# A change to a kernel

A Trainium2 kernel in raw Bass. Each change is traced through the code before it is run; then its result is given, and at the end why.

## The inputs

From the reference program:

~~~python
D_MODEL = 1024
BATCH = 1
SEQ = 512
DEPTH = 1
DEC_BATCH = 1
DEC_SEQ = 32
PAST_LEN = 512
CHUNK = 64
HEAD_DIM = 64
N_HEADS = D_MODEL // HEAD_DIM
N_KV_HEADS = 4
GROUP = N_HEADS // N_KV_HEADS
WINDOW = 128
N_BUCKETS = 32
MAX_DISTANCE = 128
CONV_WIDTH = 3
D_CONV = D_MODEL
N_GROUPS = 8
EXPERTS_PER_GROUP = 8
N_EXPERTS = N_GROUPS * EXPERTS_PER_GROUP
TOP_K_IN_GROUP = 2
D_EXPERT = 512
EXPERT_BLOCK = 128
RMS_EPS = 1e-6
Q_COLS = N_HEADS * HEAD_DIM
KV_COLS = N_KV_HEADS * HEAD_DIM
COL_SIZES = (Q_COLS, KV_COLS, KV_COLS, D_CONV, D_CONV, D_CONV, D_MODEL, D_MODEL)
SPLIT_POINTS = tuple(int(v) for v in np.cumsum(COL_SIZES)[:-1])
IN_COLS = sum(COL_SIZES)
kernel_name = "hybrid_swa_shortconv_hiermoe_stream_step"
_drawn_inputs = setup_inputs
def setup_inputs(seed: int = 0) -> dict:
    key = jax.random.key(seed)
    ks = jax.random.split(key, 26)
    f32 = jnp.float32
    L = DEPTH
    rows = min(WINDOW, PAST_LEN)
    def nrm(k, shape, scale):
        return jax.random.normal(k, shape, f32) * scale
    return {
        "x_prompt": nrm(ks[0], (BATCH, SEQ, D_MODEL), 1.0),
        "x_sample": nrm(ks[1], (DEC_BATCH, DEC_SEQ, D_MODEL), 1.0),
        "state_attn_k": nrm(ks[2], (L, DEC_BATCH, rows, N_KV_HEADS, HEAD_DIM), 1.0),
        "state_attn_v": nrm(ks[3], (L, DEC_BATCH, rows, N_KV_HEADS, HEAD_DIM), 1.0),
        "state_conv": nrm(ks[4], (L, DEC_BATCH, CONV_WIDTH - 1, D_CONV), 1.0),
        "c_prompt": nrm(ks[5], (BATCH, D_MODEL), 1.0),
        "c_sample": nrm(ks[6], (DEC_BATCH, D_MODEL), 1.0),
        "rel_bias": nrm(ks[7], (N_BUCKETS, N_HEADS), 0.5),
        "w_ada": nrm(ks[8], (L, D_MODEL, 6 * D_MODEL), D_MODEL ** -0.5),
        "b_ada": nrm(ks[9], (L, 6 * D_MODEL), 0.02),
        "norm1_w": 1.0 + nrm(ks[10], (L, D_MODEL), 0.05),
        "w_in": nrm(ks[11], (L, D_MODEL, IN_COLS), D_MODEL ** -0.5),
        "q_norm_w": 1.0 + nrm(ks[12], (L, HEAD_DIM), 0.05),
        "k_norm_w": 1.0 + nrm(ks[13], (L, HEAD_DIM), 0.05),
        "attn_sinks": nrm(ks[14], (L, N_HEADS), 1.0),
        "conv_w": nrm(ks[15], (L, CONV_WIDTH, D_CONV), CONV_WIDTH ** -0.5),
        "w_out": nrm(ks[16], (L, D_MODEL, D_MODEL), D_MODEL ** -0.5),
        "norm2_w": 1.0 + nrm(ks[17], (L, D_MODEL), 0.05),
        "w_router_group": nrm(ks[18], (L, D_MODEL, N_GROUPS), D_MODEL ** -0.5),
        "b_router_group": nrm(ks[19], (L, N_GROUPS), 0.01),
        "w_router_expert": nrm(ks[20], (L, N_GROUPS, D_MODEL, EXPERTS_PER_GROUP), D_MODEL ** -0.5),
        "b_router_expert": nrm(ks[21], (L, N_GROUPS, EXPERTS_PER_GROUP), 0.01),
        "w_gate": nrm(ks[22], (L, N_EXPERTS, D_MODEL, D_EXPERT), D_MODEL ** -0.5),
        "w_up": nrm(ks[23], (L, N_EXPERTS, D_MODEL, D_EXPERT), D_MODEL ** -0.5),
        "w_down": nrm(ks[24], (L, N_EXPERTS, D_EXPERT, D_MODEL), D_EXPERT ** -0.5),
    }
def setup_inputs(seed=0):
    import zlib
    import numpy as np
    out = dict(_drawn_inputs(seed))
    spreads = {}
    factors = {'q_norm_w': 8.0, 'attn_sinks': 15.204, 'b_router_group': 8.0, 'b_router_expert': 5.416}
    for name, (base, spread) in spreads.items():
        noise = np.random.default_rng([zlib.crc32(name.encode()), seed]).standard_normal(out[name].shape)
        drawn = base * np.exp(spread * noise) if base else spread * noise
        out[name] = jnp.asarray(drawn.astype(out[name].dtype))
    for name, factor in factors.items():
        out[name] = (out[name] * factor).astype(out[name].dtype)
    return out
~~~

## The kernel

This version passes the check below. Parts that the changes do not touch are left out, as marked.

~~~python
from contextlib import ExitStack
import concourse.bass as bass
from concourse import mybir
F32 = mybir.dt.float32
F32R = mybir.dt.float32r
BF16 = mybir.dt.bfloat16
F16 = mybir.dt.float16
U32 = mybir.dt.uint32
I32 = mybir.dt.int32
ALU = mybir.AluOpType
ACT = mybir.ActivationFunctionType
AX = mybir.AxisListType
P = 128
D = 1024
KT8 = D // P
SEQ = 512
DEC = 32
WIN = 128
HD = 64
NH = 16
NKV = 4
NG = 8
EPG = 8
NE = NG * EPG
DE = 512
EPS = 1e-6
PAD = 2
NT = PAD + SEQ + PAD + DEC
HALF = NT // 2
SAMP = PAD + SEQ + PAD
TILES = [(PAD + P * t, P, 0) for t in range(SEQ // P)] + [(SAMP, DEC, 1)]
NTT = len(TILES)
NTOK = SEQ + DEC
C_Q, C_K, C_V, C_B = 0, NH * HD, (NH + NKV) * HD, (NH + 2 * NKV) * HD
C_C, C_U, C_GA, C_GC = C_B + D, C_B + 2 * D, C_B + 3 * D, C_B + 4 * D
NJ = D // P
NREL = 384
MASKED = -1.0e30
CAP = 64
FORCED = 2
NSING = NE // 2
NDOUB = 16
NBLK = NSING + NDOUB
NBODY = NSING // 2
OOB = 2048.0
ORDER = (0, 1, 4, 2, 3)
O_EXP, O_SING, O_DOUB = 0, NE + NDOUB, NE + NDOUB + NBODY + 1
O_SUM = O_DOUB + NBODY + 1
O_FULL = O_SUM + 2
O_N = O_FULL + NSING + 1
R_N1, R_CW, R_ST, R_QN, R_KN, R_C, R_ALL = 0, 8, 32, 48, 49, 50, 66
class Chain:
    def __init__(self, eng, sem):
        self.eng, self.sem, self.base, self.n = eng, sem, 0, 0
    def __call__(self, ins):
        self.n += 1
        ins.then_inc(self.sem, 1)
        self.eng.wait_ge(self.sem, self.base + self.n)
    def enter(self, i, per):
        self.start, self.per = self.base + self.n, per
        self.base, self.n = self.start + i * per, 0
    def leave(self, iterations):
        assert self.n == self.per, self.n
        self.base, self.n = self.start + iterations * self.per, 0
def encoder_step(nc, ins, outs):
    g = ins
    y_p, y_s, nk_p, nv_p, ncv_p, nk_s, nv_s, ncv_s = outs
    with ExitStack() as ctx:
        def sb(name, shape, dt=F32):
            return ctx.enter_context(nc.sbuf_tensor(name, shape, dt))
        def rounded(name, places):
            with ExitStack() as inner:
                at, tensors = 0, []
                for i, (off, n) in enumerate(places):
                    if off > at:
                        inner.enter_context(nc.sbuf_tensor(f"{name}_gap{i}", [P, off - at], F32))
                    tensors.append(inner.enter_context(nc.sbuf_tensor(f"{name}_r{i}", [P, n], F32R)))
                    at = off + n
            return [t[:, :] for t in tensors]
        def sem(name):
            return ctx.enter_context(nc.semaphore(name))
        mod_dram = nc.dram_tensor("mod_dram", [2, 6 * D], F32)
        bias_dram = nc.dram_tensor("bias_dram", [NH, NREL], F32)
        biasq_dram = nc.dram_tensor("biasq_dram", [NH, P, 2 * P], F32)
        h2_dram = nc.dram_tensor("h2_dram", [NTOK, D], F32).ap()
        w_dram = nc.dram_tensor("w_dram", [2 * NTOK, 2], F32).ap()
        yc_dram = nc.dram_tensor("yc_dram", [2 * NTOK, D], F32).ap()
        KV_HI = (0, 4096)
        W_HI, H_HI, W_LO, W_LO2, W_HI2 = (4096, 4096), (8192, KT8 * NT), (16384, 4096), (20480, 2048), (22528, 2048)
        wkv_hi, w_hi4, h_hi, w_lo4, w_lo2, w_hi2 = rounded("ws", [KV_HI, W_HI, H_HI, W_LO, W_LO2, W_HI2])
        ws = sb("ws", [P, 6, 4096])
# ... lines 92 to 101 left out
        small = sb("small", [P, 160])
        dsti = sb("dsti", [P, NBLK + 2], U32)
        toki = sb("toki", [P, NBLK + 2], U32)
        held, held_at = sb("held", [P, 64]), [0]
        kvcur = sb("kvcur", [P, SEQ + WIN + DEC + 6 * HD])
        kcur = kvcur[:, 0:SEQ + WIN + DEC]
        vcur = kvcur[:, SEQ + WIN + DEC:].rearrange("p (t n) -> p t n", t=6)
        cur = sb("cur", [P, 4], U32)
        oinfo = sb("oinfo", [1, O_N], I32)
        wts = sb("wts", [P, NTT, 2, 2])
        wsl = sb("wsl", [P, 4])
        ARENA = 21024
        WV_AT = 12544
        h_lo, wv_place = rounded("arena", [(0, KT8 * NT), (WV_AT, 2048)])
        arena = sb("arena", [P, ARENA])
        def region(off, n):
            assert off + n <= ARENA
            return arena[:, off:off + n]
# ... lines 120 to 132 left out
        qraw, q2, rq, _, sga, sgc, tmpA, cbuf, cu, cv, tB = named
# ... lines 134 to 154 left out
        mflat = merged[:, :, :].rearrange("p k n -> p (k n)")
# ... lines 156 to 159 left out
        x1 = region(0, NTT * D).rearrange("p (t n) -> p t n", t=NTT)
# ... lines 161 to 169 left out
        ro = [0]
        def route(n):
            ro[0] += n
            return mflat[:, ro[0] - n:ro[0]]
        eo = [0]
        def early(n):
            eo[0] += n
            return kvcur[:, eo[0] - n:eo[0]]
# ... lines 178 to 217 left out
        obuf = route(O_N)
        stab = route(NBLK)
        iota128 = region(NTT * D + D, P)
        rowhot = region(NTT * D + D + P, NTT * P).bitcast(F16).rearrange("p (i n) -> p i n", i=2 * NTT)
        blkhot = region(NTT * D + D + P + NTT * P, NTT * NBLK).bitcast(F16).rearrange("p (i n) -> p i n", i=2 * NTT)
        assert ro[0] <= NJ * NT
        rb72 = small[:, 64:136]
        o = NTT * D
        wdoub = [mflat[:, 0:4096], region(o, 4096), region(o + 4096, 4096)]
        o += 8192
        xg = [region(o, D), region(o + D, D)]
        xT = [region(o + 2 * D, D).rearrange("p (k n) -> p k n", k=KT8), kvcur[:, 0:D].rearrange("p (k n) -> p k n", k=KT8)]
        yb = [region(o + 3 * D, D), region(o + 4 * D, D)]
        g2bc = region(o + 5 * D, 2 * D).rearrange("p (s n) -> p s n", s=2)
        hTm = region(o + 7 * D, DE).rearrange("p (k n) -> p k n", k=4)
        sg, hh_ = misc[:, 0:DE], misc[:, DE:2 * DE]
# ... lines 234 to 240 left out
        ps = ctx.enter_context(nc.psum_tensor("ps", [P, 8, 512], F32))
# ... lines 242 to 246 left out
        y_rows = [y_p[0, P * t:P * t + P, :] for t in range(4)] + [y_s[0]]
        mats = (wge, wue, wde)
        wi = [ws[:, 4 + i // 4, (i % 4) * 1024:(i % 4) * 1024 + 1024].rearrange("p (k n) -> p k n", k=KT8)
              for i in range(6)]
        def tiles(ap, n):
            return [ap[:, 1024 * i:1024 * i + 1024].rearrange("p (k n) -> p k n", k=KT8) for i in range(n)]
        wi_hi = tiles(w_hi4, 4) + tiles(w_hi2, 2)
# ... lines 254 to 260 left out
        WI_COL = [C_Q, C_C, C_U, C_GC, C_GA, C_B]
        def both(buf):
            return ps[:, 2 * buf:2 * buf + 2, 0:HALF]
        def halves(ap):
            return ap.rearrange("p (h n) -> p h n", h=2)
        rows_ld, state_ld, misc_ld = sem("rows_ld"), sem("state_ld"), sem("misc_ld")
        tile_ld = [sem(f"tile_ld{t}") for t in range(NTT)]
# ... lines 268 to 276 left out
        out_st, kout_st = sem("out_st"), sem("kout_st")
# ... lines 278 to 289 left out
        outT_rdy, wsl_ld, w_st = sem("outT_rdy"), [sem(f"wsl_ld{c}") for c in range(2)], sem("w_st")
# ... lines 291 to 298 left out
        slot_mm, table_rdy, oinfo_rdy = sem("slot_mm"), sem("table_rdy"), sem("oinfo_rdy")
        slot_used = [sem(f"slot_used{i}") for i in range(6)]
        doub_ld, doub_used = ([sem(f"doub_{n}{i}") for i in range(3)] for n in ("ld", "used"))
        items_mm, items_rdy = sem("items_mm"), sem("items_rdy")
        xg_ld = [sem(f"xg_ld{i}") for i in range(2)]
        mxT_mm, mxT_act, mxT_dve, silu_rdy, hm_rdy, hTm_mm, hTm_rdy, y_mid, y_dve, y_free, y_st = (
            [sem(f"{n}{c}") for c in "sd"] for n in ("mxT_mm", "mxT_act", "mxT_dve", "silu_rdy", "hm_rdy", "hTm_mm", "hTm_rdy",
                                                   "y_mid", "y_dve", "y_free", "y_st"))
        fin_rdy = sem("fin_rdy")
        act_ch, dve_ch, pool_ch, pool_ch2 = (sem(n) for n in ("act_ch", "dve_ch", "pool_ch", "pool_ch2"))
        block = ctx.enter_context(nc.Block())
        def hold(eng):
            held_at[0] += 1
            cell = held[:, held_at[0] - 1:held_at[0]]
            if eng is nc.vector:
                return eng.tensor_copy(cell, epsc)
            return eng.tensor_tensor(cell, epsc, epsc, ALU.add)
        S_BANK = ((4, 6), (5, 7))
        PT_BANK = (4, 5)
        O_BANK, OS_BANK = 7, 6
        S_AT = (7, 7, 7, 7, 7)
        PV_AT = tuple((7, what, t) for what, t in (("T", 0), ("T", 1), ("V", 0), ("T", 2), ("V", 1), ("T", 3), ("V", 2), ("T", 4),
                                                   ("V", 3), ("V", 4)))
        ITEMS = [(t, hh) for t in range(NTT) for hh in range(2)]
        def window(t):
            if t == 0:
                return 0, P, P
            if t < 4:
                return P * (t - 1), 0, 2 * P
            return SEQ, 0, WIN + DEC
        @block.sync
        def _(sp):
            for t in range(NTT):
                sp.dma_start(xt[t][0:TILES[t][1], :], x_rows[t]).then_inc(tile_ld[t], 16)
            sp.wait_ge(rows_ld, 16 * 9)
            sp.wait_ge(state_ld, 64)
# ... lines 335 to 379 left out
            def expert(item):
                return sp.value_load(oinfo[0:1, bass.ds(item + O_EXP, 1)], min_val=0, max_val=NE - 1)
            def flag(at):
                return sp.value_load(oinfo[0:1, bass.ds(at, 1)], min_val=0, max_val=1)
            def load_single(blk):
                of = [expert(2 * blk + e) for e in range(2)]
                both_there = flag(blk + O_FULL)
                def half_loads(halves):
                    for s in range(6):
                        if s % 2 in halves:
                            sp.wait_ge(slot_used[s], blk)
                            sp.dma_start(ws[:, s, :], mats[s // 2][bass.ds(of[s % 2], 1)].rearrange("e p n -> p (e n)")).then_inc(slot_ld[s], 16)
                        else:
                            sp.sem_inc(slot_ld[s], 16)
# ... lines 394 to 397 left out
            def load_double(k):
                of = expert(k + NE)
                for s in range(3):
                    sp.wait_ge(doub_used[s], k + 1)
                    sp.dma_start(wdoub[s], mats[s][bass.ds(of, 1)].rearrange("e p n -> p (e n)")).then_inc(doub_ld[s], 16)
            sp.wait_ge(wts_rdy, 1)
            doubles = flag(O_DOUB)
# ... lines 405 to 413 left out
                doubles = flag(i + O_DOUB + 1)
                with sp.If(doubles > 0):
                    load_double(i + 1)
            stored = [sp.value_load(oinfo[0:1, O_SUM + c:O_SUM + c + 1], min_val=1, max_val=NSING + 1) for c in range(2)]
            for c in range(2):
                sp.wait_ge(y_free[c], stored[c])
            for t, (_, rows, _) in enumerate(TILES):
                sp.dma_start(ws[0:rows, t, 0:2 * D],
                             yc_dram[2 * P * t:2 * P * t + 2 * rows, :].rearrange("(p c) n -> p (c n)", c=2)).then_inc(tile_ld[t], 16)
            for t, (_, rows, _) in enumerate(TILES):
                sp.wait_ge(fin_rdy, t + 1)
                sp.dma_start(y_rows[t], ws[0:rows, t, 0:D]).then_inc(out_st, 16)
            sp.wait_ge(out_st, 16 * (6 + NTT))
            sp.wait_ge(kout_st, 32)
        @block.gpsimd
        def _(pool):
# ... lines 430 to 442 left out
            pool.memset(cpad[:], 0.0).then_inc(zero_rdy, 1)
            pool.memset(small[:], 0.0).then_inc(zero_rdy, 1)
            pool.memset(bada, 0.0).then_inc(zero_rdy, 1)
            pool.wait_ge(zero_rdy, 3)
            pool.memset(small[:, 0:20], 1.0).then_inc(zero_rdy, 1)
            pool.memset(den, 1.0).then_inc(zero_rdy, 1)
            pool.memset(epsc, EPS).then_inc(zero_rdy, 1)
# ... lines 450 to 460 left out
            def bias_load(j):
                src = bass.AP(biasq_dram, j * (2 * P * 2 * P), [[2 * P, P], [P * 2 * P, 2], [1, 2 * P]])
                pool.dma_start(bt, src).then_inc(bias_ld, 16)
            def ada_store(j):
                pool.wait_ge(ada_evac, j + 1)
                for s in range(2):
                    dst = bass.AP(mod_dram, j * 512 + (4 * 512 + 6 * D * s), [[P, 4], [1, P]])
                    pool.dma_start(dst, adaout[s:P:32, :]).then_inc(ada_st, 16)
            bias_load(0)
            def halve(i, j, count):
                pool.wait_ge(wi_ld[i], 16 * j + 16)
                hold(nc.gpsimd)
                pool.tensor_copy(wi_hi[i], wi[i]).then_inc(w_high, 1)
                pool.wait_ge(w_high, count)
                pool.tensor_tensor(wi_lo[i], wi[i], wi_hi[i].bitcast(F32), ALU.subtract).then_inc(w_low, 1)
# ... lines 476 to 492 left out
            with pool.Fori(0, NJ - 1) as j:
# ... lines 494 to 503 left out
                hold(nc.gpsimd)
                pool.tensor_copy(vcur[:, :, :], vT[:, :, bass.ds(HD * kv, HD)]).then_inc(kcur_rdy, 1)
                for i in (4, 5):
                    halve(i, j + 1, 6 * j + (7 + i))
            ada_store(NJ - 1)
            pool.wait_ge(pv_mm, 5 * NJ)
            hold(nc.gpsimd)
            pool.memset(kvcur[:, :], 0.0).then_inc(route_cst, 1)
            pool.wait_ge(route_cst, 1)
            pool.iota(iota64, [[1, NE]], base=0, channel_multiplier=0, allow_small_or_imprecise_dtypes=True).then_inc(route_cst, 1)
            pool.memset(wts[:, :, :, :], 0.0).then_inc(route_cst, 1)
            pool.wait_ge(merged_rdy, NJ)
            pool.iota(iota128, [[1, P]], base=0, channel_multiplier=0, allow_small_or_imprecise_dtypes=True).then_inc(route_cst, 1)
            pool.wait_ge(mix_mm, NTT)
            pool.iota(icol, [[0, 1]], base=0, channel_multiplier=1, allow_small_or_imprecise_dtypes=True).then_inc(route_cst, 1)
            pool.iota(bedges, [[1, NBLK]], base=0, channel_multiplier=0, allow_small_or_imprecise_dtypes=True).then_inc(route_cst, 1)
            pool.iota(val, [[2 * P, NTT], [1, 2]], base=-int(OOB), channel_multiplier=2,
                      allow_small_or_imprecise_dtypes=True).then_inc(route_cst, 1)
# ... lines 522 to 524 left out
            pool.wait_ge(h2T_mm, NTT)
            for c in range(2):
                ch(pool.memset(xg[c], 0.0))
            pool.wait_ge(table_rdy, 2)
            chs = (ch, Chain(pool, pool_ch2))
            def gather(col, c):
                chs[c](pool.tensor_copy(cur[:, c:c + 1], toki[:, col]))
                hold(nc.gpsimd)
                pool.indirect_dma_start(
                    out=xg[c], out_offset=None, in_=h2_dram,
                    in_offset=bass.IndirectOffsetOnAxis(ap=cur[:, c:c + 1], axis=0),
                    bounds_check=NTOK - 1, oob_is_err=False).then_inc(xg_ld[c], 16)
            def gather_and_scatter(k, c, first):
                ahead = 2 if c == 0 else 1
                chs[c](pool.tensor_copy(cur[:, 2 + c:3 + c], dsti[:, bass.ds(k + first, 1)]))
                hold(nc.gpsimd)
                pool.indirect_dma_start(
                    out=wsl[:, 2 * c:2 * c + 2], out_offset=None, in_=w_dram,
                    in_offset=bass.IndirectOffsetOnAxis(ap=cur[:, 2 + c:3 + c], axis=0),
                    bounds_check=2 * NTOK - 1, oob_is_err=False).then_inc(wsl_ld[c], 16)
                pool.wait_ge(mxT_mm[c], k + ahead)
                pool.wait_ge(xg_ld[c], 16 * k + 16 * ahead)
                hold(nc.gpsimd)
                gather(bass.ds(k + (first + ahead), 1), c)
                pool.wait_ge(y_dve[c], k + 1)
                hold(nc.gpsimd)
                pool.indirect_dma_start(
                    out=yc_dram, out_offset=bass.IndirectOffsetOnAxis(ap=cur[:, 2 + c:3 + c], axis=0),
                    in_=yb[c], in_offset=None,
                    bounds_check=2 * NTOK - 1, oob_is_err=False).then_inc(y_st[c], 16)
                pool.wait_ge(y_st[c], 16 * k + 16)
                hold(nc.gpsimd).then_inc(y_free[c], 1)
            ch(pool.memset(wsl[:, :], 0.0))
            gather(slice(0, 1), 0)
            gather(slice(NSING, NSING + 1), 1)
            pool.wait_ge(mxT_mm[0], 1)
            pool.wait_ge(xg_ld[0], 16)
            hold(nc.gpsimd)
            gather(slice(1, 2), 0)
            pool.wait_ge(w_st, 32)
            pool.wait_ge(oinfo_rdy, 1)
            with pool.Fori(0, NBODY) as i:
                chs[0].enter(i, 4)
                chs[1].enter(i, 2)
                singles = pool.value_load(oinfo[0:1, bass.ds(i + O_SING, 1)], min_val=0, max_val=1)
                with pool.If(singles > 0):
                    for u in range(2):
                        gather_and_scatter(2 * i + u, 0, 0)
                doubles = pool.value_load(oinfo[0:1, bass.ds(i + O_DOUB, 1)], min_val=0, max_val=1)
                with pool.If(doubles > 0):
                    gather_and_scatter(i, 1, NSING)
        @block.tensor
        def _(pe):
            pe.wait_ge(const_rdy, 7)
# ... lines 579 to 585 left out
            last.then_inc(pastT_mm, 1)
            def ada(c, stage, bank, col, count):
                pe.wait_ge(ada_ld[stage], count)
                for k in range(KT8):
                    for q in range(4):
                        last = nc.tensor.matmul(ps[32 * q:32 * q + 32, bank, col:col + P], cpad[:, k, :],
                                                wstage[stage][:, k, P * q:P * q + P],
                                                start=(k == 0), stop=(k == KT8 - 1))
                last.then_inc(ada_mm, 1)
# ... lines 595 to 620 left out
            def project(w_hi, w_lo, buf, hooks=()):
                for k in range(KT8):
                    for part, (w, x) in enumerate(((w_hi, hT_hi), (w_hi, hT_lo), (w_lo, hT_hi))):
                        for h in range(2):
                            last = nc.tensor.matmul(ps[:, 2 * buf + h, 0:HALF], w[:, k, :],
                                                    x[:, k, HALF * h:HALF * h + HALF],
                                                    start=(k == 0 and part == 0), stop=(k == KT8 - 1 and part == 2))
                    if k == KT8 - 1:
                        last.then_inc(proj_mm, 1)
                    for at, what, *arg in hooks:
                        if at == k:
                            what(*arg)
            def sumsq():
                for h in range(2):
                    last = nc.tensor.matmul(ps[:, 6 + h, 0:HALF], bones[:, :], q2[:, HALF * h:HALF * h + HALF],
                                            start=True, stop=True)
                last.then_inc(ss_mm, 1)
# ... lines 638 to 665 left out
                def step(i, buf, free, count, hooks=()):
                    pe.wait_ge(w_low, 6 * j + (i + 1))
                    pe.wait_ge(free, count)
                    project(wi_hi[i], wi_lo[i], buf, hooks)
                def q_sumsq():
                    pe.wait_ge(sq_rdy, j + 3)
                    pe.wait_ge(oT_used, j + 1)
                    sumsq()
# ... lines 674 to 687 left out
                def p_transposes(t):
                    _, w0, n = window(t)
                    pe.wait_ge(pn_rdy, 5 * j + (t + 1))
                    if t >= 2:
                        pe.wait_ge(pT_rdy, 5 * j + (t - 1))
                    for kk in range(w0 // P, 2):
                        m = min(P, n - P * kk + w0)
                        for hh in range(2):
                            at = 2 * P * kk + P * hh
                            last = nc.tensor.transpose(ps[0:m, PT_BANK[t % 2], at:at + P],
                                                       s_all[:, 2 * t + hh, P * kk:P * kk + m], ident[:, :])
                    last.then_inc(pT_mm, 1)
# ... lines 700 to 762 left out
            def ranks(n):
                pe.wait_ge(M_rdy, n + 1)
                if n == 0:
                    pe.wait_ge(outT_rdy, 3)
                t = ORDER[n]
                for u in range(n + 1):
                    for c in range(2):
                        last = nc.tensor.matmul(ps[:, 7, NE * t:NE * t + NE], ones[:, :] if u < n else upper[:, :],
                                                M2[:, 2 * ORDER[u] + c, :], start=(u == 0 and c == 0), stop=(u == n and c == 1))
                return last
# ... lines 773 to 794 left out
            def rows_transposed(k, c):
                pe.wait_ge(xg_ld[c], 16 * k + 16)
                src = xg[c].rearrange("q (p k) -> q k p", k=KT8)
                for b in range(KT8):
                    last = nc.tensor.transpose(ps[:, 2 + b // 4, P * (b % 4):P * (b % 4) + P], src[:, b, :], ident[:, :])
                last.then_inc(mxT_mm[c], 1)
            def hidden_transposed(k, c):
                pe.wait_ge(hm_rdy[c], k + 1)
                src = hh_.rearrange("q (p k) -> q k p", k=4)
                for b in range(4):
                    last = nc.tensor.transpose(ps[:, 6, P * b:P * b + P], src[:, b, :], ident[:, :])
                last.then_inc(hTm_mm[c], 1)
                pe.wait_ge(hTm_rdy[c], k + 1)
            def gate_up(c, m, weights, ready, given):
                for s in ready:
                    pe.wait_ge(*s)
                for k in range(KT8):
                    for e in range(2):
                        last = nc.tensor.matmul(ps[CAP * e:CAP * e + CAP, m, :], xT[c][:, k, CAP * e:CAP * e + CAP],
                                                weights[e][:, k, :], start=(k == 0), stop=(k == KT8 - 1))
                        if k == KT8 - 1 and e < len(given) - 1:
                            last.then_inc(given[e], 1)
                last.then_inc(given[-1], 1)
            def down(weights, ready, given):
                for s in ready:
                    pe.wait_ge(*s)
                for k in range(4):
                    for h in range(2):
                        for e in range(2):
                            last = nc.tensor.matmul(ps[CAP * e:CAP * e + CAP, 4 + h, :], hTm[:, k, CAP * e:CAP * e + CAP],
                                                    weights[e][:, k, 512 * h:512 * h + 512], start=(k == 0), stop=(k == 3))
                            if k == 3 and h == 1 and e < len(given) - 1:
                                last.then_inc(given[e], 1)
                last.then_inc(given[-1], 1)
            def single(blk):
                pe.wait_ge(mxT_act[0], blk + 1)
                pe.wait_ge(mxT_dve[0], blk + 1)
                for m in range(2):
                    w = [ws[:, 2 * m + e, :].rearrange("p (k n) -> p k n", k=KT8) for e in range(2)]
                    gate_up(0, m, w, [(slot_ld[2 * m + e], 16 * blk + 16) for e in range(2)], slot_used[2 * m:2 * m + 2])
                rows_transposed(blk + 1, 0)
                hidden_transposed(blk, 0)
                w = [ws[:, 4 + e, :].rearrange("p (k n) -> p k n", k=4) for e in range(2)]
                down(w, [(slot_ld[4 + e], 16 * blk + 16) for e in range(2)], slot_used[4:6])
                pe.wait_ge(mxT_act[0], blk + 2)
                pe.wait_ge(mxT_dve[0], blk + 2)
            def double(k):
                rows_transposed(k, 1)
                pe.wait_ge(mxT_act[1], k + 1)
                pe.wait_ge(mxT_dve[1], k + 1)
                for m in range(2):
                    w = wdoub[m].rearrange("p (k n) -> p k n", k=KT8)
                    gate_up(1, m, [w, w], [(doub_ld[m], 16 * k + 16)], [doub_used[m]])
                hidden_transposed(k, 1)
                w = wdoub[2].rearrange("p (k n) -> p k n", k=4)
                down([w, w], [(doub_ld[2], 16 * k + 16)], [doub_used[2]])
# ... lines 851 to 861 left out
        def _(act):
# ... lines 863 to 907 left out
            def square(free, count):
                act.wait_ge(free, count)
                nc.scalar.activation(q2, qraw, ACT.Square).then_inc(sq_rdy, 1)
            def root(count):
                act.wait_ge(ss_mm, count)
                nc.scalar.activation(halves(rq), ps[:, 6:8, 0:HALF], ACT.Sqrt, bias=epsc, scale=1.0 / HD).then_inc(ss_used, 1)
            def v_out(t):
                rows = TILES[t][1]
                act.wait_ge(v_mm, t + 1)
                nc.scalar.activation(vT[0:rows, t if t < 4 else 5, :], ps[0:rows, 4 + t % 2, 0:256], ACT.Copy).then_inc(v_rdy, 1)
# ... lines 918 to 972 left out
            act.wait_ge(ada_st, 32 * NJ)
            act.wait_ge(merged_rdy, NJ)
            for dst, part in ((a2bc, 4), (b2bc, 3)):
                act.dma_start(dst[:, 0, :], bass.AP(mod_dram, part * D, [[0, P], [1, D]])).then_inc(g1_ld, 16)
            act.dma_start(n2bc, bass.AP(g["norm2_w"].tensor, 0, [[0, P], [1, D]])).then_inc(g1_ld, 16)
            act.wait_ge(outT_rdy, 3)
            act.dma_start(ncv_p[0, 0].rearrange("r (k p) -> (r k) p", p=P), convrow[0:16, :]).then_inc(out_st, 16)
            act.dma_start(ncv_s[0, 0].rearrange("r (k p) -> (r k) p", p=P), convrow[16:32, :]).then_inc(out_st, 16)
            def norm_rows(n):
                t = ORDER[n]
# ... lines 983 to 993 left out
            def h2_out(n):
                t = ORDER[n]
                rows = TILES[t][1]
                act.wait_ge(h2_rdy, n + 1)
                act.dma_start(h2_dram[P * t:P * t + rows, :], h2b[0:rows, n % 2, :]).then_inc(h2_st[n % 2], 16)
            def h2T_out(n):
                rows = TILES[ORDER[n]][1]
                act.wait_ge(h2T_mm, n + 1)
                if n >= 2:
                    act.wait_ge(rt_mm, n - 1)
                nc.scalar.activation(h2T[:, n % 2, :, 0:rows], ps[:, 4:6, :].rearrange("p b (k n) -> p (b k) n", k=4)[:, :, 0:rows],
                                     ACT.Copy).then_inc(h2T_rdy, 1)
# ... lines 1006 to 1016 left out
            act.dma_start(w_dram[8 * P:2 * NTOK, :].rearrange("(p c) s -> p (c s)", c=2),
                          wts[0:DEC, 4].rearrange("p c s -> p (c s)")).then_inc(w_st, 16)
            def rows_out(k, c):
                act.wait_ge(mxT_mm[c], k + 1)
                nc.scalar.activation(xT[c][:, 0:4, :], ps[:, 2, :].rearrange("p (k n) -> p k n", k=4), ACT.Copy).then_inc(mxT_act[c], 1)
            def hidden(k, c, gate_done):
                act.wait_ge(*gate_done)
                nc.scalar.activation(sg, ps[:, 0, :], ACT.Silu).then_inc(silu_rdy[c], 1)
                if c == 0:
                    rows_out(k + 1, 0)
# ... lines 1027 to 1038 left out
        def _(dve):
            ch = Chain(dve, dve_ch)
            V = nc.vector
# ... lines 1042 to 1053 left out
            def kv_rest(n, w, hi, lo):
                dve.wait_ge(kv_high, n)
                V.tensor_tensor(lo, w, hi.bitcast(F32), ALU.subtract).then_inc(kv_low, 1)
# ... lines 1057 to 1183 left out
            def modulate(n):
                t = ORDER[n]
                _, rows, s = TILES[t]
                dve.wait_ge(sq2_rdy, n + 1)
                ch(V.reciprocal(rstd2[0:rows, t:t + 1], ssq2[0:rows, t:t + 1]))
                ch(V.scalar_tensor_tensor(out=h2b[0:rows, n % 2, :], in0=x1[0:rows, t, :], scalar=rstd2[0:rows, t:t + 1],
                                          in1=a2bc[0:rows, s, :], op0=ALU.mult, op1=ALU.mult))
                V.tensor_tensor(h2b[0:rows, n % 2, :], h2b[0:rows, n % 2, :], b2bc[0:rows, s, :], ALU.add).then_inc(h2_rdy, 1)
# ... lines 1192 to 1247 left out
            def over_tiles(v):
                return v.rearrange("p (o n) -> p o n", o=1).to_broadcast([P, NTT, NE])
# ... lines 1250 to 1256 left out
            def column(v, n):
                return v.rearrange("p (i o) -> p i o", o=1).to_broadcast([P, 2 * NTT, n])
            def row(v, n):
                return v.rearrange("p (o n) -> p o n", o=1).to_broadcast([P, 2 * NTT, n])
# ... lines 1261 to 1264 left out
            ch(V.tensor_tensor(blkhot, column(dblk, NBLK), row(bedges, NBLK), ALU.is_equal))
            V.tensor_tensor(blkhot, blkhot, column(val, NBLK), ALU.mult).then_inc(dest_rdy, 1)
            ch(V.memset(dsti[:, NBLK:NBLK + 2], int(OOB)))
            V.tensor_scalar(cmpe[0:NE, :], ends[0:NE, 0:NE], icol[0:NE, :], None, ALU.is_le)
            ch(V.scalar_tensor_tensor(out=cmpe[NE:P, :], in0=ends[NE:P, NE:], scalar=float(NE), in1=ends[NE:P, NE - 1:NE].to_broadcast([HD, NE]),
                                      op0=ALU.add, op1=ALU.subtract))
            ch(V.tensor_scalar(cmpe[NE:P, :], cmpe[NE:P, :], icol[NE:P, :], None, ALU.is_le))
            V.tensor_reduce(expc, cmpe, AX.X, ALU.add).then_inc(items_rdy, 1)
            dve.wait_ge(slot_mm, 1)
            V.tensor_scalar(dsti[:, 0:NBLK], ps[:, 6, 0:NBLK], OOB, None, ALU.add).then_inc(table_rdy, 1)
            dve.wait_ge(table_rdy, 1)
            V.tensor_scalar(toki[:, :], dsti[:, :], 1, None, ALU.logical_shift_right).then_inc(table_rdy, 1)
            dve.wait_ge(items_mm, 1)
            V.tensor_scalar(obuf[0:1, O_EXP:O_EXP + NE + NDOUB], ps[0:1, 5, 0:NE + NDOUB], float(NE - 1), None, ALU.min)
            V.tensor_scalar(obuf[0:1, O_SING:O_SING + NBODY], iota64[0:1, 0:NE:4], ends[0:1, NE - 1:NE], None, ALU.is_lt)
            V.memset(obuf[0:1, O_SING + NBODY:O_SING + NBODY + 1], 0.0)
            V.memset(obuf[0:1, O_DOUB + NBODY:O_DOUB + NBODY + 1], 0.0)
            ch(V.tensor_scalar(stab[0:1, 0:1], ends[0:1, 2 * NE - 1:2 * NE], ends[0:1, NE - 1:NE], None, ALU.subtract))
            ch(V.tensor_scalar(obuf[0:1, O_DOUB:O_DOUB + NBODY], iota64[0:1, 0:NBODY], stab[0:1, 0:1], None, ALU.is_lt))
            ch(V.tensor_reduce(obuf[0:1, O_SUM:O_SUM + 1], obuf[0:1, O_SING:O_SING + NBODY], AX.X, ALU.add))
            V.tensor_scalar(obuf[0:1, O_SUM:O_SUM + 1], obuf[0:1, O_SUM:O_SUM + 1], 2.0, 1.0, ALU.mult, ALU.add)
            ch(V.tensor_scalar(obuf[0:1, O_SUM + 1:O_SUM + 2], stab[0:1, 0:1], 1.0, None, ALU.add))
            V.memset(obuf[0:1, O_FULL + NSING:O_FULL + NSING + 1], 0.0)
            ch(V.tensor_scalar(obuf[0:1, O_FULL:O_FULL + NSING], iota64[0:1, 1:NE:2], ends[0:1, NE - 1:NE], None, ALU.is_lt))
            V.tensor_copy(oinfo[:, :], obuf[0:1, :]).then_inc(oinfo_rdy, 1)
            dve.wait_ge(gexp_rdy, 1)
            ch(V.tensor_reduce(gsum, gexp, AX.X, ALU.add))
# ... lines 1292 to 1300 left out
            def rows_out(k, c):
                dve.wait_ge(mxT_mm[c], k + 1)
                V.tensor_copy(xT[c][:, 4:8, :], ps[:, 3, :].rearrange("p (k n) -> p k n", k=4)).then_inc(mxT_dve[c], 1)
            def hidden(k, c, up_done, down_done):
                dve.wait_ge(silu_rdy[c], k + 1)
                dve.wait_ge(*up_done)
                V.tensor_tensor(hh_, sg, ps[:, 1, :], ALU.mult).then_inc(hm_rdy[c], 1)
                if c == 0:
                    rows_out(k + 1, 0)
                dve.wait_ge(hTm_mm[c], k + 1)
                V.tensor_copy(hTm, ps[:, 6, :].rearrange("p (k n) -> p k n", k=4)).then_inc(hTm_rdy[c], 1)
                dve.wait_ge(wsl_ld[c], 16 * k + 16)
                dve.wait_ge(y_free[c], k + 1)
                hold(nc.vector)
                V.tensor_scalar(yb[c], g2bc[:, 0, :], wsl[:, 2 * c:2 * c + 1], None, ALU.mult).then_inc(y_mid[c], 1)
                dve.wait_ge(y_mid[c], 2 * k + 1)
                V.scalar_tensor_tensor(out=yb[c], in0=g2bc[:, 1, :], scalar=wsl[:, 2 * c + 1:2 * c + 2], in1=yb[c],
                                       op0=ALU.mult, op1=ALU.add).then_inc(y_mid[c], 1)
                dve.wait_ge(y_mid[c], 2 * k + 2)
                dve.wait_ge(*down_done)
                V.tensor_tensor(yb[c].rearrange("p (h n) -> p h n", h=2), ps[:, 4:6, :], yb[c].rearrange("p (h n) -> p h n", h=2),
                                ALU.mult).then_inc(y_dve[c], 1)
            for c in range(2):
                hold(nc.vector).then_inc(y_free[c], 1)
            for m in range(3):
                hold(nc.vector).then_inc(doub_used[m], 1)
            rows_out(0, 0)
            dve.wait_ge(oinfo_rdy, 1)
            with dve.Fori(0, NBODY) as i:
                singles = dve.value_load(oinfo[0:1, bass.ds(i + O_SING, 1)], min_val=0, max_val=1)
                with dve.If(singles > 0):
                    for u in range(2):
                        hidden(2 * i + u, 0, (slot_used[3], 2 * i + (u + 1)), (slot_used[5], 2 * i + (u + 1)))
                doubles = dve.value_load(oinfo[0:1, bass.ds(i + O_DOUB, 1)], min_val=0, max_val=1)
                with dve.If(doubles > 0):
                    rows_out(i, 1)
                    hidden(i, 1, (doub_used[1], i + 2), (doub_used[2], i + 2))
            for t, (_, rows, _) in enumerate(TILES):
                y0, y1 = ws[0:rows, t, 0:D], ws[0:rows, t, D:2 * D]
                dve.wait_ge(tile_ld[t], 32)
                ch(V.tensor_tensor(y0, y0, y1, ALU.add))
                V.tensor_tensor(y0, y0, x1[0:rows, t, :], ALU.add).then_inc(fin_rdy, 1)
def bucket_onehot():
    import numpy as np
    table = np.zeros((32, NREL), np.float32)
    for col in range(NREL - 1):
        rel = col - 255
        n = abs(rel)
        b = n if n < 8 else 8 + min(7, max(k for k in range(8) if n * n >= 64 * 2 ** k))
        table[b + (16 if rel > 0 else 0), col] = 1.0
    return table
_INS = ["x_prompt", "x_sample", "state_attn_k", "state_attn_v", "state_conv", "c_prompt", "c_sample", "rel_bias",
        "w_ada", "b_ada", "norm1_w", "w_in", "q_norm_w", "k_norm_w", "attn_sinks", "conv_w", "w_out", "norm2_w",
        "w_router_group", "b_router_group", "w_router_expert", "b_router_expert", "w_gate", "w_up", "w_down"]
_OUTS = [(1, SEQ, D), (1, DEC, D), (1, 1, WIN, NKV, HD), (1, 1, WIN, NKV, HD), (1, 1, 2, D),
         (1, 1, WIN, NKV, HD), (1, 1, WIN, NKV, HD), (1, 1, 2, D)]
def kernel(**inputs):
# ... lines 1358 to 1366 left out
    for name, a in arrays.items():
        aps[name[3:]] = nc.dram_tensor(name, a.shape, _mybir.dt.from_np(a.dtype), kind="ExternalInput").ap()
    outs = [nc.dram_tensor(f"out_{i}", shape, F32, kind="ExternalOutput").ap() for i, shape in enumerate(_OUTS)]
# ... lines 1370 to 1373 left out
~~~

## The check

Each version is built for the chip and then run in the instruction-level simulator with its race detector on. The run must end, and the outputs must be finite and agree with the reference within bounds. A version can fail by a data race, a semaphore race, a deadlock, NaN or inf, wrong values, a read of memory that it has not written, or a refusal by the build. The simulator fills memory that was never written with NaN and refuses most reads of bytes that still belong to an earlier tile.

## Change 1, to the kernel above

~~~diff
--- before.py
+++ after.py
@@ -45,8 +45,7 @@
 OOB = 2048.0
 ORDER = (0, 1, 4, 2, 3)
 O_EXP, O_SING, O_DOUB = 0, NE + NDOUB, NE + NDOUB + NBODY + 1
-O_SUM = O_DOUB + NBODY + 1
-O_FULL = O_SUM + 2
+O_FULL = O_DOUB + NBODY + 1
 O_N = O_FULL + NSING + 1
 R_N1, R_CW, R_ST, R_QN, R_KN, R_C, R_ALL = 0, 8, 32, 48, 49, 50, 66
 class Chain:
@@ -84,7 +83,6 @@
         biasq_dram = nc.dram_tensor("biasq_dram", [NH, P, 2 * P], F32)
         h2_dram = nc.dram_tensor("h2_dram", [NTOK, D], F32).ap()
         w_dram = nc.dram_tensor("w_dram", [2 * NTOK, 2], F32).ap()
-        yc_dram = nc.dram_tensor("yc_dram", [2 * NTOK, D], F32).ap()
         KV_HI = (0, 4096)
         W_HI, H_HI, W_LO, W_LO2, W_HI2 = (4096, 4096), (8192, KT8 * NT), (16384, 4096), (20480, 2048), (22528, 2048)
         wkv_hi, w_hi4, h_hi, w_lo4, w_lo2, w_hi2 = rounded("ws", [KV_HI, W_HI, H_HI, W_LO, W_LO2, W_HI2])
@@ -106,10 +104,10 @@
         kvcur = sb("kvcur", [P, SEQ + WIN + DEC + 6 * HD])
         kcur = kvcur[:, 0:SEQ + WIN + DEC]
         vcur = kvcur[:, SEQ + WIN + DEC:].rearrange("p (t n) -> p t n", t=6)
-        cur = sb("cur", [P, 4], U32)
+        cur = sb("cur", [P, 10], U32)
         oinfo = sb("oinfo", [1, O_N], I32)
         wts = sb("wts", [P, NTT, 2, 2])
-        wsl = sb("wsl", [P, 4])
+        wsl = sb("wsl", [P, 6])
         ARENA = 21024
         WV_AT = 12544
         h_lo, wv_place = rounded("arena", [(0, KT8 * NT), (WV_AT, 2048)])
@@ -222,12 +220,13 @@
         blkhot = region(NTT * D + D + P + NTT * P, NTT * NBLK).bitcast(F16).rearrange("p (i n) -> p i n", i=2 * NTT)
         assert ro[0] <= NJ * NT
         rb72 = small[:, 64:136]
+        tosi = small[:, 64:64 + NBLK + 2].bitcast(U32)
         o = NTT * D
         wdoub = [mflat[:, 0:4096], region(o, 4096), region(o + 4096, 4096)]
         o += 8192
         xg = [region(o, D), region(o + D, D)]
         xT = [region(o + 2 * D, D).rearrange("p (k n) -> p k n", k=KT8), kvcur[:, 0:D].rearrange("p (k n) -> p k n", k=KT8)]
-        yb = [region(o + 3 * D, D), region(o + 4 * D, D)]
+        ybs, ybd = [region(o + 3 * D, D), region(0, D)], region(o + 4 * D, D)
         g2bc = region(o + 5 * D, 2 * D).rearrange("p (s n) -> p s n", s=2)
         hTm = region(o + 7 * D, DE).rearrange("p (k n) -> p k n", k=4)
         sg, hh_ = misc[:, 0:DE], misc[:, DE:2 * DE]
@@ -304,7 +303,7 @@
         mxT_mm, mxT_act, mxT_dve, silu_rdy, hm_rdy, hTm_mm, hTm_rdy, y_mid, y_dve, y_free, y_st = (
             [sem(f"{n}{c}") for c in "sd"] for n in ("mxT_mm", "mxT_act", "mxT_dve", "silu_rdy", "hm_rdy", "hTm_mm", "hTm_rdy",
                                                    "y_mid", "y_dve", "y_free", "y_st"))
-        fin_rdy = sem("fin_rdy")
+        x1_st = sem("x1_st")
         act_ch, dve_ch, pool_ch, pool_ch2 = (sem(n) for n in ("act_ch", "dve_ch", "pool_ch", "pool_ch2"))
         block = ctx.enter_context(nc.Block())
         def hold(eng):
@@ -414,16 +413,7 @@
                 doubles = flag(i + O_DOUB + 1)
                 with sp.If(doubles > 0):
                     load_double(i + 1)
-            stored = [sp.value_load(oinfo[0:1, O_SUM + c:O_SUM + c + 1], min_val=1, max_val=NSING + 1) for c in range(2)]
-            for c in range(2):
-                sp.wait_ge(y_free[c], stored[c])
-            for t, (_, rows, _) in enumerate(TILES):
-                sp.dma_start(ws[0:rows, t, 0:2 * D],
-                             yc_dram[2 * P * t:2 * P * t + 2 * rows, :].rearrange("(p c) n -> p (c n)", c=2)).then_inc(tile_ld[t], 16)
-            for t, (_, rows, _) in enumerate(TILES):
-                sp.wait_ge(fin_rdy, t + 1)
-                sp.dma_start(y_rows[t], ws[0:rows, t, 0:D]).then_inc(out_st, 16)
-            sp.wait_ge(out_st, 16 * (6 + NTT))
+            sp.wait_ge(out_st, 16 * 6)
             sp.wait_ge(kout_st, 32)
         @block.gpsimd
         def _(pool):
@@ -525,7 +515,7 @@
             pool.wait_ge(h2T_mm, NTT)
             for c in range(2):
                 ch(pool.memset(xg[c], 0.0))
-            pool.wait_ge(table_rdy, 2)
+            pool.wait_ge(table_rdy, 3)
             chs = (ch, Chain(pool, pool_ch2))
             def gather(col, c):
                 chs[c](pool.tensor_copy(cur[:, c:c + 1], toki[:, col]))
@@ -534,27 +524,56 @@
                     out=xg[c], out_offset=None, in_=h2_dram,
                     in_offset=bass.IndirectOffsetOnAxis(ap=cur[:, c:c + 1], axis=0),
                     bounds_check=NTOK - 1, oob_is_err=False).then_inc(xg_ld[c], 16)
-            def gather_and_scatter(k, c, first):
-                ahead = 2 if c == 0 else 1
-                chs[c](pool.tensor_copy(cur[:, 2 + c:3 + c], dsti[:, bass.ds(k + first, 1)]))
+            def weights(col, c, to):
+                chs[c](pool.tensor_copy(cur[:, 2 + c:3 + c], dsti[:, col]))
                 hold(nc.gpsimd)
                 pool.indirect_dma_start(
-                    out=wsl[:, 2 * c:2 * c + 2], out_offset=None, in_=w_dram,
+                    out=wsl[:, 2 * to:2 * to + 2], out_offset=None, in_=w_dram,
                     in_offset=bass.IndirectOffsetOnAxis(ap=cur[:, 2 + c:3 + c], axis=0),
                     bounds_check=2 * NTOK - 1, oob_is_err=False).then_inc(wsl_ld[c], 16)
+            def add_rows(n, c, at, src):
+                for dst, last, col in ((y_p[0], SEQ - 1, at), (y_s[0], DEC - 1, at + 1)):
+                    pool.indirect_dma_start(
+                        out=dst, out_offset=bass.IndirectOffsetOnAxis(ap=cur[0:n, col:col + 1], axis=0),
+                        in_=src[0:n], in_offset=None,
+                        bounds_check=last, oob_is_err=False, compute_op=ALU.add).then_inc(y_st[c], 16)
+            def places(col, c, at, r):
+                chs[c](pool.tensor_copy(cur[r, at:at + 1], toki[r, col]))
+                chs[c](pool.tensor_copy(cur[r, at + 1:at + 2], tosi[r, col]))
+            def gather_next(k, c, first, ahead):
                 pool.wait_ge(mxT_mm[c], k + ahead)
                 pool.wait_ge(xg_ld[c], 16 * k + 16 * ahead)
                 hold(nc.gpsimd)
                 gather(bass.ds(k + (first + ahead), 1), c)
-                pool.wait_ge(y_dve[c], k + 1)
+            def single(k, u):
+                pool.wait_ge(wsl_ld[0], 16 * k + 16)
                 hold(nc.gpsimd)
-                pool.indirect_dma_start(
-                    out=yc_dram, out_offset=bass.IndirectOffsetOnAxis(ap=cur[:, 2 + c:3 + c], axis=0),
-                    in_=yb[c], in_offset=None,
-                    bounds_check=2 * NTOK - 1, oob_is_err=False).then_inc(y_st[c], 16)
-                pool.wait_ge(y_st[c], 16 * k + 16)
-                hold(nc.gpsimd).then_inc(y_free[c], 1)
+                weights(bass.ds(k + 1, 1), 0, 1 - u)
+                gather_next(k, 0, 0, 2)
+                places(bass.ds(k, 1), 0, 4, slice(0, CAP))
+                places(bass.ds(k, 1), 0, 6, slice(CAP, P))
+                for e in range(2):
+                    if e == 0:
+                        pool.wait_ge(y_dve[0], k + 1)
+                    else:
+                        pool.wait_ge(y_st[0], 64 * k + 32)
+                    hold(nc.gpsimd)
+                    add_rows(CAP + CAP * e, 0, 4 + 2 * e, ybs[u])
+                pool.wait_ge(y_st[0], 64 * k + 64)
+                hold(nc.gpsimd).then_inc(y_free[0], 1)
+            def double(k):
+                gather_next(k, 1, NSING, 1)
+                places(bass.ds(k + NSING, 1), 1, 8, slice(0, P))
+                pool.wait_ge(y_dve[1], k + 1)
+                hold(nc.gpsimd)
+                add_rows(P, 1, 8, ybd)
+                pool.wait_ge(wsl_ld[1], 16 * k + 16)
+                hold(nc.gpsimd)
+                weights(bass.ds(k + (NSING + 1), 1), 1, 2)
+                pool.wait_ge(y_st[1], 32 * k + 32)
+                hold(nc.gpsimd).then_inc(y_free[1], 1)
             ch(pool.memset(wsl[:, :], 0.0))
+            ch(pool.memset(cur[:, 6:8], int(OOB)))
             gather(slice(0, 1), 0)
             gather(slice(NSING, NSING + 1), 1)
             pool.wait_ge(mxT_mm[0], 1)
@@ -562,17 +581,20 @@
             hold(nc.gpsimd)
             gather(slice(1, 2), 0)
             pool.wait_ge(w_st, 32)
+            weights(slice(0, 1), 0, 0)
+            weights(slice(NSING, NSING + 1), 1, 2)
+            pool.wait_ge(x1_st, 16 * NTT)
             pool.wait_ge(oinfo_rdy, 1)
             with pool.Fori(0, NBODY) as i:
-                chs[0].enter(i, 4)
-                chs[1].enter(i, 2)
+                chs[0].enter(i, 12)
+                chs[1].enter(i, 4)
                 singles = pool.value_load(oinfo[0:1, bass.ds(i + O_SING, 1)], min_val=0, max_val=1)
                 with pool.If(singles > 0):
                     for u in range(2):
-                        gather_and_scatter(2 * i + u, 0, 0)
+                        single(2 * i + u, u)
                 doubles = pool.value_load(oinfo[0:1, bass.ds(i + O_DOUB, 1)], min_val=0, max_val=1)
                 with pool.If(doubles > 0):
-                    gather_and_scatter(i, 1, NSING)
+                    double(i)
         @block.tensor
         def _(pe):
             pe.wait_ge(const_rdy, 7)
@@ -996,6 +1018,7 @@
                 rows = TILES[t][1]
                 act.wait_ge(h2_rdy, n + 1)
                 act.dma_start(h2_dram[P * t:P * t + rows, :], h2b[0:rows, n % 2, :]).then_inc(h2_st[n % 2], 16)
+                act.dma_start(y_rows[t], x1[0:rows, t, :]).then_inc(x1_st, 16)
             def h2T_out(n):
                 rows = TILES[ORDER[n]][1]
                 act.wait_ge(h2T_mm, n + 1)
@@ -1274,6 +1297,8 @@
             V.tensor_scalar(dsti[:, 0:NBLK], ps[:, 6, 0:NBLK], OOB, None, ALU.add).then_inc(table_rdy, 1)
             dve.wait_ge(table_rdy, 1)
             V.tensor_scalar(toki[:, :], dsti[:, :], 1, None, ALU.logical_shift_right).then_inc(table_rdy, 1)
+            dve.wait_ge(table_rdy, 2)
+            V.tensor_scalar(tosi[:, :], toki[:, :], SEQ, None, ALU.bitwise_xor).then_inc(table_rdy, 1)
             dve.wait_ge(items_mm, 1)
             V.tensor_scalar(obuf[0:1, O_EXP:O_EXP + NE + NDOUB], ps[0:1, 5, 0:NE + NDOUB], float(NE - 1), None, ALU.min)
             V.tensor_scalar(obuf[0:1, O_SING:O_SING + NBODY], iota64[0:1, 0:NE:4], ends[0:1, NE - 1:NE], None, ALU.is_lt)
@@ -1281,9 +1306,6 @@
             V.memset(obuf[0:1, O_DOUB + NBODY:O_DOUB + NBODY + 1], 0.0)
             ch(V.tensor_scalar(stab[0:1, 0:1], ends[0:1, 2 * NE - 1:2 * NE], ends[0:1, NE - 1:NE], None, ALU.subtract))
             ch(V.tensor_scalar(obuf[0:1, O_DOUB:O_DOUB + NBODY], iota64[0:1, 0:NBODY], stab[0:1, 0:1], None, ALU.is_lt))
-            ch(V.tensor_reduce(obuf[0:1, O_SUM:O_SUM + 1], obuf[0:1, O_SING:O_SING + NBODY], AX.X, ALU.add))
-            V.tensor_scalar(obuf[0:1, O_SUM:O_SUM + 1], obuf[0:1, O_SUM:O_SUM + 1], 2.0, 1.0, ALU.mult, ALU.add)
-            ch(V.tensor_scalar(obuf[0:1, O_SUM + 1:O_SUM + 2], stab[0:1, 0:1], 1.0, None, ALU.add))
             V.memset(obuf[0:1, O_FULL + NSING:O_FULL + NSING + 1], 0.0)
             ch(V.tensor_scalar(obuf[0:1, O_FULL:O_FULL + NSING], iota64[0:1, 1:NE:2], ends[0:1, NE - 1:NE], None, ALU.is_lt))
             V.tensor_copy(oinfo[:, :], obuf[0:1, :]).then_inc(oinfo_rdy, 1)
@@ -1301,7 +1323,7 @@
             def rows_out(k, c):
                 dve.wait_ge(mxT_mm[c], k + 1)
                 V.tensor_copy(xT[c][:, 4:8, :], ps[:, 3, :].rearrange("p (k n) -> p k n", k=4)).then_inc(mxT_dve[c], 1)
-            def hidden(k, c, up_done, down_done):
+            def hidden(k, c, yb, w, up_done, down_done):
                 dve.wait_ge(silu_rdy[c], k + 1)
                 dve.wait_ge(*up_done)
                 V.tensor_tensor(hh_, sg, ps[:, 1, :], ALU.mult).then_inc(hm_rdy[c], 1)
@@ -1312,34 +1334,30 @@
                 dve.wait_ge(wsl_ld[c], 16 * k + 16)
                 dve.wait_ge(y_free[c], k + 1)
                 hold(nc.vector)
-                V.tensor_scalar(yb[c], g2bc[:, 0, :], wsl[:, 2 * c:2 * c + 1], None, ALU.mult).then_inc(y_mid[c], 1)
+                V.tensor_scalar(yb, g2bc[:, 0, :], wsl[:, 2 * w:2 * w + 1], None, ALU.mult).then_inc(y_mid[c], 1)
                 dve.wait_ge(y_mid[c], 2 * k + 1)
-                V.scalar_tensor_tensor(out=yb[c], in0=g2bc[:, 1, :], scalar=wsl[:, 2 * c + 1:2 * c + 2], in1=yb[c],
+                V.scalar_tensor_tensor(out=yb, in0=g2bc[:, 1, :], scalar=wsl[:, 2 * w + 1:2 * w + 2], in1=yb,
                                        op0=ALU.mult, op1=ALU.add).then_inc(y_mid[c], 1)
                 dve.wait_ge(y_mid[c], 2 * k + 2)
                 dve.wait_ge(*down_done)
-                V.tensor_tensor(yb[c].rearrange("p (h n) -> p h n", h=2), ps[:, 4:6, :], yb[c].rearrange("p (h n) -> p h n", h=2),
+                V.tensor_tensor(yb.rearrange("p (h n) -> p h n", h=2), ps[:, 4:6, :], yb.rearrange("p (h n) -> p h n", h=2),
                                 ALU.mult).then_inc(y_dve[c], 1)
-            for c in range(2):
+            for c in (0, 0, 1):
                 hold(nc.vector).then_inc(y_free[c], 1)
             for m in range(3):
                 hold(nc.vector).then_inc(doub_used[m], 1)
+            dve.wait_ge(x1_st, 16 * NTT)
             rows_out(0, 0)
             dve.wait_ge(oinfo_rdy, 1)
             with dve.Fori(0, NBODY) as i:
                 singles = dve.value_load(oinfo[0:1, bass.ds(i + O_SING, 1)], min_val=0, max_val=1)
                 with dve.If(singles > 0):
                     for u in range(2):
-                        hidden(2 * i + u, 0, (slot_used[3], 2 * i + (u + 1)), (slot_used[5], 2 * i + (u + 1)))
+                        hidden(2 * i + u, 0, ybs[u], u, (slot_used[3], 2 * i + (u + 1)), (slot_used[5], 2 * i + (u + 1)))
                 doubles = dve.value_load(oinfo[0:1, bass.ds(i + O_DOUB, 1)], min_val=0, max_val=1)
                 with dve.If(doubles > 0):
                     rows_out(i, 1)
-                    hidden(i, 1, (doub_used[1], i + 2), (doub_used[2], i + 2))
-            for t, (_, rows, _) in enumerate(TILES):
-                y0, y1 = ws[0:rows, t, 0:D], ws[0:rows, t, D:2 * D]
-                dve.wait_ge(tile_ld[t], 32)
-                ch(V.tensor_tensor(y0, y0, y1, ALU.add))
-                V.tensor_tensor(y0, y0, x1[0:rows, t, :], ALU.add).then_inc(fin_rdy, 1)
+                    hidden(i, 1, ybd, 2, (doub_used[1], i + 2), (doub_used[2], i + 2))
 def bucket_onehot():
     import numpy as np
     table = np.zeros((32, NREL), np.float32)
~~~

### Trace

1. The diff, in order.
 - `O_SUM` is removed and `O_FULL` moves down by 2, so `oinfo` and `obuf` shrink.
 - `yc_dram` is removed.
 - `cur` grows from 4 to 10 columns and `wsl` from 4 to 6.
 - `tosi` is a U32 view of `small[:, 64:114]`.
 - `yb` becomes `ybs` (old place 0 and `region(0, D)`) and `ybd`.
 - `fin_rdy` is replaced by `x1_st`.
 - sync: the final load and store are gone, and the `out_st` wait drops to 96.
 - gpsimd: `table_rdy` 3, and new `weights`, `add_rows`, `places`, `gather_next`, `single`, `double`; chains enter with 12 and 4.
 - scalar: `h2_out` also stores x1 to `y_rows[t]`.
 - vector: `tosi` is computed, the `O_SUM` lines go, `hidden` takes `yb, w`, there are two initial `y_free[0]` increments, an `x1_st` wait, and the final sum is gone.

2. Info table. The printed readers of `O_SUM` were the two `stored` loads, both removed. The writes before `tensor_copy(oinfo...)` are still followed by chained instructions, the last being the `O_FULL` one, so the copy sees complete data.

3. Index values. `val` has base -2048, and `dsti` adds 2048, giving 2·token + c. `toki` is then the token, 0..543, or 1024 for an empty row. `tosi = toki ^ 512`: token 5 gives 517, token 511 gives 1023, token 512 gives 0, token 543 gives 31, empty gives 1536. With bound 511 on `toki` only prompt rows land in `y_p[0]`; with bound 31 on `tosi` only the 32 sample rows land in `y_s[0]`. An empty row lands nowhere. By the Trainium skill's page on DVE scalar operands, logical bit operations treat an immediate as a raw pattern, so 512 is exact; U32 in and out matches the shift beside it.

4. Does `tosi` destroy live bytes? It lies inside `rb72` (columns 64:136). The reader of `rb72` is in left-out lines (scores/router); the vector write follows the router work that yields `blkhot` and `slot_mm`. `epsc`, needed by every `hold`, cannot lie there, since `rb72` already overwrote those columns. The printed lines show no later reader. `table_rdy` goes 1, 2, 3, with vector waiting for 1 and 2 between, so gpsimd at 3 has all three tables.

5. Is x1 in the output before an add? Scalar issues the store after `h2_rdy >= n + 1`, which follows `modulate` reading x1 of that tile, so x1 is written. `x1_st` collects 5 × 16 = 80. Both gpsimd, before the loop, and vector, before `rows_out(0, 0)`, wait for `16 * NTT` = 80, the full total. Tile 4 stores 32 rows into `y_s[0]`. The store therefore precedes every accumulate.

6. `ybs[1]` is `region(0, D)`, x1 of tile 0. Its readers include the modulation on vector (chained by `ch`, so vector has waited for it), the scalar squares behind `sq2_rdy`, and the store behind `x1_st`. The removed final sum was the last reader. Its first write is in `hidden(1, ...)`, after the 80. The bytes are free.

7. Do accumulates overlap? The skill's DMA page says nothing protects the destination between read and write of an accumulate, and duplicates within one DMA lose additions. A single block has two experts, so a token can be in both halves. For e=0 rows 0:64 use `cur[0:64, 4:6]`. For e=1, n=128 with columns 6:8; rows 0..63 were set to 2048 by the chained memset and `places` writes only 64..127. 2048 exceeds both bounds. Each DMA holds the tokens of one expert, which are distinct.
 - k=0: two DMAs, wait 32, two more, wait 64. k=1: `y_st[0]` 96, then 128. k=31: 2016, then 2048. Only the two being awaited are in flight.
 - The double issues two, then waits `32 * k + 32` before the body ends, and starts after the single's waits. All accumulates into one tensor are serial. The pair within one call targets different tensors.

8. Buffer reuse. `y_free[0]` starts at 2. Vector k=0 wants 1, k=1 wants 2, k=2 wants 3, which needs gpsimd's release of block 0, the last user of `ybs[0]`; k=31 wants 32, meaning 30 releases (0..29), 29 being the last user of `ybs[1]`. Could gpsimd's first release arrive before vector's second initial one? It follows `y_dve[0] >= 1`, which comes later on vector's strict FIFO. `y_free[1]` remains one ahead.

9. Weight slots. Before the loop, block 0 goes to slot 0 and double 0 to slot 2. `single(k, u)` waits `wsl_ld[0] >= 16 * k + 16`, then fetches k+1 into slot `1 - u`. The reader of that slot was block k-1, and gpsimd passed `y_dve[0] >= k` in `single(k-1)`. Vector reads slot u for k = 2i+u; parity matches across iterations, as u=1 loads slot 0. One load is in flight per semaphore. The double's next load follows both `y_dve[1] >= k + 1` and `wsl_ld[1]`. Last trips read column 32 and column 48, within 50. The final prefetched weights are unused.

10. `cur` reuse. Columns 2 and 3 are rewritten after their load is awaited. Columns 0 and 1 follow `xg_ld` (16k+32 for c=0, 16k+16 for c=1). Columns 4..7 follow `y_st[0] >= 64 * k + 64` of the previous block, 8..9 follow `y_st[1]`. Copies stay on their own partitions, starts 0 and 64, and each is chained before a DMA reads it; a `hold` follows every wait that guards a DMA.

11. Chain counts. `single`: weights 1, gather 1, places 4, total 6, twice is 12. `double`: gather 1, places 2, weights 1, total 4. Both match `enter`. A skipped branch stays skipped later, because the flags are of the form index < count.

12. `hold` cells: `held` has 64. Printed calls after the change: gpsimd 2 (`halve`, `vcur`) counted with its loops about 4, start 6, two singles 14, double 6; vector 9. That is 39. Left-out lines hold more; 25 cells remain. The count cannot be closed on printed lines.

13. Hang test. Pool `single(0)` wants `mxT_mm[0] >= 2`; tensor reaches it in `single(0)` after gate and up, needing only the gather of block 1, already issued. Vector's `wsl_ld` for block 1 is issued at the head of pool's `single(0)`, earlier than `y_dve` 1. `double(0)` wants `mxT_mm[1] >= 1`, tensor's first act there. Vector's `x1_st` depends only on scalar stores. No cycle appears.

14. Legality and end. Accumulating DMA is issued from gpsimd, as the DMA page requires, fp32 to fp32, into outputs at offset 0. gpsimd awaits every add; `out_st` reaches 96 from the other six stores (the passing code waited 6+NTT). SBUF grows by 8 columns and shrinks by 2, which is small.

15. Weighing. No definite fault follows. The riskiest access is the accumulate into `y_p[0]` with a token in both experts of a block, closed by `pool.wait_ge(y_st[0], 64 * k + 32)` and the 2048 rows in `cur[0:64, 6:8]`. What remains is the unseen `held` count and unseen readers of `small`. The forecast is a pass.

Verdict before the run: it passes the check (chance of passing: 81 in 100).

### Result

The version failed with a data race.

~~~text
RaceCondition: Serialization hazard (Pool instruction with Q7 core 4 reading SBUF partitions 64-79 then Pool instruction with Q7 core 0 reading SBUF partitions 64-79): the earlier instruction completes at semaphore $226 >= 48 and engine Pool has only waited for $226 >= 32 when the current instruction issues; two Q7 cores both reading, or both writing, the same 16 SBUF partitions at the same time can corrupt data and hang the Pool engine (seen on trn2 hardware). Make the Pool engine wait for the earlier instruction's completion before it issues the current one.
Earlier instruction:
I-804 :  PL DMACopy out=[dt.float32@arena_set+13312:[[21024, 128], [1, 1024]]] in=[dt.float32@h2_dram_set:[[1024, 544], [1, 1024]], dt.uint32@cur_set:[[10, 128], [1, 1]], R[Pool_val_543_802]] queue=qPoolDynamic mode=Copy oob_is_err=False cce_op=AluOpType.bypass single_packet=False ant_dge_precooked=False  update:S[xg_ld0]+=16
Current instruction:
I-823 :  PL TensorCopy out=[dt.uint32@cur_set+646:[[10, 64], [1, 1]]] in=[dt.uint32@toki_set:R[Pool_tmp_828][[50, 64], [1, 1]]]  update:S[pool_ch]++1
~~~

## Trying a fix

The message sets I-804, the gather into `xg[0]` that raises `xg_ld0` to 48, against I-823, the copy from `toki` into 64 rows of `cur`. In `single(0, 0)`, `gather_next` waits for 32, issues that gather and goes on. Its core 4 reads the offsets at partitions 64-79. `places(bass.ds(k, 1), 0, 6, slice(CAP, P))` starts at partition 64, where core 0 serves the same partitions. That added line set the fault off. Before the copies Pool waits for the increments of neither the later `weights` load nor the double path's gather and load. A repair should make the copy start at partition 0 and restore 2048 in rows 0:64 afterwards. No other printed Pool compute operand starts at 64.

~~~diff
--- before.py
+++ after.py
@@ -552,5 +552,6 @@
                 gather_next(k, 0, 0, 2)
                 places(bass.ds(k, 1), 0, 4, slice(0, CAP))
-                places(bass.ds(k, 1), 0, 6, slice(CAP, P))
+                places(bass.ds(k, 1), 0, 6, slice(0, P))
+                chs[0](pool.memset(cur[0:CAP, 6:8], int(OOB)))
                 for e in range(2):
                     if e == 0:
@@ -587,5 +588,5 @@
             pool.wait_ge(oinfo_rdy, 1)
             with pool.Fori(0, NBODY) as i:
-                chs[0].enter(i, 12)
+                chs[0].enter(i, 14)
                 chs[1].enter(i, 4)
                 singles = pool.value_load(oinfo[0:1, bass.ds(i + O_SING, 1)], min_val=0, max_val=1)
~~~

Both copies and the memset start at partition 0, so each core keeps its own partitions whatever DMA is in flight. The chain orders copy, memset and add, and rows 0:64 are out of bounds again before the second add. Each `single` now makes seven chained calls, two make 14, as `enter` says. No `hold` cell is added. The remaining risk is a fault the first one hid, such as in the accumulating stores or the `y_free` counts. Chance of passing: 77 in 100.

The patched version passed the check.

The run confirms the cause; with both copies and the memset starting at partition 0, each core keeps to its own partitions, so the fault is cured, though the patched version was not run on a chip. The try's word "later" in "the later `weights` load" is wrong: `weights` is issued before `gather_next`. Nothing waits for its `wsl_ld[0]` increment before the copies. Each `single` issues one more chained Pool instruction. The memset of `cur[:, 6:8]` before the loop is now redundant.

## Why change 1 failed

The rule comes from the message: two Q7 cores must not both read, or both write, the same 16 SBUF partitions unless Pool has waited for the earlier instruction. A Pool compute instruction counts its cores from its operand's start partition, and the `chs[c]` waits cover the copies, not the DMA.

Before the change the printed Pool copies near a gather all started at partition 0, which protected them without a wait. A chip would be exposed too: corruption and a hang were seen on trn2; this version was not run on one.

The trace in hindsight. Step 10 met the place and closed it wrongly: "Copies stay on their own partitions, starts 0 and 64, and each is chained before a DMA reads it". It checked which bytes of `cur` were touched, and took start 64 to be as harmless as start 0. It never asked which core serves partition 64, nor what Pool instruction was still running.

The printed code shows both: `slice(CAP, P)` gives the first printed Pool compute operand that is sliced to start off partition 0, and `gather_next`, two lines before it, ends in an `indirect_dma_start` that nothing awaits before the copies. The byte ranges written are indeed disjoint, but the hazard needs only two cores both reading, or both writing, one partition group, with the earlier instruction not waited for.

Step 14 tested the legality of the accumulating DMA but not the start partitions of the new Pool copies. Step 15 consequently ranked the accumulate as the riskiest access. The index values of step 3 and the chain counts of step 11 hold on recount. The run of the patched version showed no second fault.

To carry over. When a change gives a Pool compute instruction an operand that starts off partition 0, or puts another Pool instruction before such a one, work out which core serves each 16 partitions. Check that Pool has waited for every earlier Pool instruction, DMAs reading an index column included, in which a different core reads partitions that this one reads, or writes partitions that it writes. Bytes that one core writes and another then reads need a wait as well.
